# A change to a kernel

A Trainium2 kernel in raw Bass. Each change is traced through the code before it is run; then its result is given, and at the end why.

## The inputs

From the reference program:

~~~python
D_MODEL = 1024
BATCH = 1
SEQ = 128
DEPTH = 1
DEC_BATCH = 1
DEC_SEQ = 512
PAST_LEN = 128
GRID_W = 64
CONV_W = 512
CONV_K = 3
RET_HEADS = 4
RET_DK = 128
RET_DV = 128
RET_W = RET_HEADS * RET_DV
MIX_W = CONV_W + RET_W
IN_COLS = 3 * CONV_W + 2 * RET_HEADS * RET_DK + 2 * RET_W
CHUNK = 128
N_GROUPS = 4
EXPERTS_PER_GROUP = 8
N_EXPERTS = N_GROUPS * EXPERTS_PER_GROUP
TOP_K_INNER = 2
D_EXPERT = 256
ROPE_BASE = 10000.0
EPS = 1e-6
kernel_name = "hybrid_conv_retention_hmoe_diffusion_step"
_drawn_inputs = setup_inputs
def setup_inputs(seed: int = 0) -> dict:
    key = jax.random.key(seed)
    ks = jax.random.split(key, 24)
    f32 = jnp.float32
    nrm = lambda k, shape, s: jax.random.normal(k, shape, f32) * s
    base_decay = jnp.linspace(math.log(1.0 / 32.0), math.log(1.0 / 512.0), RET_HEADS, dtype=f32)
    st_shape = (DEC_BATCH, DEPTH, RET_HEADS, RET_DK, RET_DV)
    return {
        "x_prompt": nrm(ks[0], (BATCH, SEQ, D_MODEL), 1.0),
        "x_sample": nrm(ks[1], (DEC_BATCH, DEC_SEQ, D_MODEL), 1.0),
        "state_ret_fwd": nrm(ks[2], st_shape, 0.5),
        "state_ret_bwd": nrm(ks[3], st_shape, 0.5),
        "c": nrm(ks[4], (DEC_BATCH, D_MODEL), 1.0),
        "c_ctx": nrm(ks[5], (D_MODEL,), 1.0),
        "norm_mix_g": 1.0 + nrm(ks[6], (DEPTH, D_MODEL), 0.02),
        "norm_ffn_g": 1.0 + nrm(ks[7], (DEPTH, D_MODEL), 0.02),
        "w_ada": nrm(ks[8], (DEPTH, D_MODEL, 6 * D_MODEL), 0.5 * D_MODEL ** -0.5),
        "b_ada": nrm(ks[9], (DEPTH, 6 * D_MODEL), 0.02),
        "w_in": nrm(ks[10], (DEPTH, D_MODEL, IN_COLS), D_MODEL ** -0.5),
        "conv_w": nrm(ks[11], (DEPTH, CONV_K, CONV_W), CONV_K ** -0.5),
        "ret_decay_fwd": base_decay[None, :] + nrm(ks[12], (DEPTH, RET_HEADS), 0.01),
        "ret_decay_bwd": base_decay[None, :] + nrm(ks[13], (DEPTH, RET_HEADS), 0.01),
        "w_out": nrm(ks[14], (DEPTH, MIX_W, D_MODEL), MIX_W ** -0.5),
        "w_router_group": nrm(ks[15], (DEPTH, D_MODEL, N_GROUPS), D_MODEL ** -0.5),
        "b_router_group": nrm(ks[16], (DEPTH, N_GROUPS), 0.01),
        "w_router_expert": nrm(ks[17], (DEPTH, D_MODEL, N_EXPERTS), D_MODEL ** -0.5),
        "b_router_expert": nrm(ks[18], (DEPTH, N_EXPERTS), 0.01),
        "w_gate_e": nrm(ks[19], (DEPTH, N_EXPERTS, D_MODEL, D_EXPERT), D_MODEL ** -0.5),
        "w_up_e": nrm(ks[20], (DEPTH, N_EXPERTS, D_MODEL, D_EXPERT), D_MODEL ** -0.5),
        "w_down_e": nrm(ks[21], (DEPTH, N_EXPERTS, D_EXPERT, D_MODEL), D_EXPERT ** -0.5),
        "final_norm_g": 1.0 + nrm(ks[22], (D_MODEL,), 0.02),
    }
def setup_inputs(seed=0):
    import zlib
    import numpy as np
    out = dict(_drawn_inputs(seed))
    spreads = {}
    factors = {'state_ret_fwd': 3.157,
     'state_ret_bwd': 3.066,
     'norm_ffn_g': 4.75,
     'b_router_group': 8.0,
     'b_router_expert': 8.0,
     'final_norm_g': 2.825}
    for name, (base, spread) in spreads.items():
        noise = np.random.default_rng([zlib.crc32(name.encode()), seed]).standard_normal(out[name].shape)
        drawn = base * np.exp(spread * noise) if base else spread * noise
        out[name] = __import__('jax').numpy.asarray(drawn.astype(out[name].dtype))
    for name, factor in factors.items():
        out[name] = (out[name] * factor).astype(out[name].dtype)
    return out
~~~

## The kernel

This version passes the check below. Parts that the changes do not touch are left out, as marked.

~~~python
from contextlib import ExitStack
import numpy as np
import concourse.bass as bass
from concourse import mybir
P = 128
D = 1024
KT = D // P
NT = 5
TOK = NT * P
LAT = TOK - P
GRID_W = 64
CB = 4
HEADS = 4
DH = 128
W = HEADS * DH
SL = 512
EXPERTS = 32
# ... lines 18 to 20 left out
BLK = 64
# ... lines 22 to 27 stand in the diff
SLOT = KT * 2 * DE + 2 * D
ADA_FIRST = 4
ADA_ALL = 12
N_IN = 7
IN_ORDER = (1, 2, 0, 3, 4, 5, 6)
FIRST_EXPERT_ITEM = ADA_ALL + N_IN + 2
# ... lines 34 to 36 left out
FAR = 65536
# ... lines 38 to 41 left out
HALF_TOK = TOK // 2
SLOTS = (3, 0, 1, 2) + (0, 1, 2, 0, 1, 2, 0) + (1, 2, 0, 3, 1, 2, 0, 3) + (1, 2)
E_SLOTS = (0, 3, 1, 2)
CHOICE = (640, 1280)
# ... lines 46 to 51 stand in the diff
ALU = mybir.AluOpType
ACT = mybir.ActivationFunctionType
X = mybir.AxisListType.X
CONSTS = {}
def const_table():
    i = np.arange(P, dtype=np.float64)
    parts = {}
# ... lines 59 to 67 left out
    bc = lambda row: np.repeat(np.asarray(row, np.float64).reshape(1, -1), P, 0)
    parts["desc_group"] = bc(GROUPS - np.arange(GROUPS))
    parts["desc_inner"] = bc(PER_GROUP - np.arange(PER_GROUP))
# ... lines 71 to 76 stand in the diff
    early["fwd_on"] = (i[None, :] >= i[:, None]) * 1.0
# ... lines 78 to 90 left out
    at = 0
# ... lines 92 to 94 left out
    at = 0
# ... lines 96 to 98 left out
    pack = lambda d: np.ascontiguousarray(np.concatenate(list(d.values()), 1).astype(np.float32))
    return pack(parts), pack(early), np.ascontiguousarray(rope.astype(np.float32))
# ... lines 101 to 107 stand in the diff
        def sb(name, shape, dt=F32):
            return ctx.enter_context(nc.sbuf_tensor(name, shape, dt))
        def sem(name):
            return ctx.enter_context(nc.semaphore(name))
        bank = [ctx.enter_context(nc.psum_tensor(f"bank{b}", [P, SL], F32)) for b in range(8)]
# ... lines 113 to 120 left out
        x = sb("x", [P, NT, D])
        xn_lo = over_it("xn_lo", KT * TOK, offset_of(NT * D))[:, :].rearrange("p (k t) -> p k t", k=KT)
# ... lines 123 to 129 stand in the diff
        g_mix = sb("g_mix", [P, KT])
        conv_w = sb("conv_taps", [P, 3, CB])
# ... lines 132 to 134 left out
        tail = [ring[:, s, KT * SL:SLOT] for s in range(NSLOT)]
# ... lines 136 to 145 left out
        arena_a = sb("arena_a", [P, KT * TOK])
# ... lines 147 to 150 left out
        def k(name):
            lo, hi = CONSTS[name]
            return kept[:, lo:hi]
# ... lines 154 to 158 left out
        gate = arena_b[:, 7680:10240].rearrange("p (t n) -> p t n", t=NT)
# ... lines 160 to 166 stand in the diff
        def e(name):
            lo, hi = CONSTS[name]
# ... lines 169 to 178 left out
        xn2 = [arena_a[:, D * ((t + 3) % NT):D * ((t + 3) % NT) + D] for t in range(NT)]
        part = arena_c[:, 0:512]
# ... lines 181 to 186 stand in the diff
        hid = arena_b[:, 9728:10240].rearrange("p (b n) -> p b n", b=2)
# ... lines 188 to 195 stand in the diff
        got = flat[:, 0:2 * NT * D].rearrange("p (t j n) -> p t j n", t=NT, j=2)
        outb = flat[:, 2 * NT * D:(2 * NT + 2) * D].rearrange("p (b n) -> p b n", b=2)
        sq7 = flat[:, (2 * NT + 2) * D:(2 * NT + 3) * D]
        g_fin = arena_a[:, 0:D]
        ring_in = [sem(f"ring_in{s}") for s in range(NSLOT)]
        c_in, kept_in, x_in, small_in = sem("c_in"), sem("kept_in"), sem("x_in"), sem("small_in")
        decay_in, g_mix_in = sem("decay_in"), sem("g_mix_in")
        state_in, gffn_in, gfin_in = sem("state_in"), sem("gffn_in"), sem("gfin_in")
# ... lines 204 to 209 left out
        ssq_done, ms_done, root_done, rstd_done = (sem(n) for n in ("ssq_done", "ms_done", "root_done", "rstd_done"))
        xs_ready, xT_mm, xT_act, xT_dve, xn_act, xn_dve = (sem(n) for n in (
            "xs_ready", "xT_mm", "xT_act", "xT_dve", "xn_act", "xn_dve"))
        xn_hi_ready, xn_lo_ready, w_hi_ready, w_lo_ready, quarter_mm, x_again = (sem(n) for n in (
# ... lines 214 to 220 stand in the diff
        qkT_mm, kT_ev, qT_ev, sc_mm, sm_ready, o_mm = (sem(n) for n in (
            "qkT_mm", "kT_ev", "qT_ev", "sc_mm", "sm_ready", "o_mm"))
        osq_done, oms_done, oroot_done, yr_ready, yT_mm, yT_ev = (sem(n) for n in (
            "osq_done", "oms_done", "oroot_done", "yr_ready", "yT_mm", "yT_ev"))
# ... lines 225 to 237 stand in the diff
        gated, ssq3_done, ms3_done, root3_done, out_ready = (sem(n) for n in (
            "gated", "ssq3_done", "ms3_done", "root3_done", "out_ready"))
        stored = [sem("stored0"), sem("stored1")]
        step = sem("dve_step")
# ... lines 242 to 257 left out
        early_uses = [SLOTS.count(s) for s in range(NSLOT)]
        e_slot = E_SLOTS
# ... lines 260 to 281 left out
        def released(eng, slot, item):
            before = [n for n in range(item) if SLOTS[n] == slot]
            if not before:
                return
            kind, s = items[before[-1]]
            if slot == 3 and len(before) == 1:
                eng.wait_ge(proj_mm, proj_groups(N_IN))
            elif kind == "ada":
                eng.wait_ge(mod_mm, s + 1)
            elif kind == "in":
                eng.wait_ge(w_lo_ready, 4 * (s + 1))
            else:
                eng.wait_ge(wout_mm, 2 * NT - 1 + s)
        block = ctx.enter_context(nc.Block())
        @block.sync
# ... lines 297 to 303 stand in the diff
            def expert_weights(s, gate_src, up_src, down_src):
                sp.dma_start(w_gate(s), gate_src).then_inc(ring_in[s], 16)
                sp.dma_start(w_up(s), up_src).then_inc(ring_in[s], 16)
                sp.dma_start(w_down(s), down_src).then_inc(ring_in[s], 16)
            for n, (kind, s) in enumerate(items):
                released(sp, slot_of(n), n)
                if kind == "ada":
                    src = ada_v[:, :, SL * s:SL * s + SL]
                elif kind == "in":
                    src = win_v[:, :, SL * IN_ORDER[s]:SL * IN_ORDER[s] + SL]
                else:
                    src = wout_v[:, :, SL * s:SL * s + SL]
                sp.dma_start(wide(n), src).then_inc(ring_in[slot_of(n)], 16)
            sp.wait_ge(new_out, 32)
            sp.wait_ge(mod_out, 16 * 4)
            for c in range(4):
                sp.wait_ge(rows_in[c], 16)
# ... lines 321 to 336 stand in the diff
                with sp.Fori(0, count) as m:
                    for j in range(2):
                        sp.wait_ge(down_mm, m * 2 + (EXPERTS - 1 + j))
                        who = sp.value_load(ov_tab[0:1, bass.ds(m * 2 + j, 1)], min_val=0, max_val=EXPERTS - 1)
                        ex = bass.ds(who, 1)
# ... lines 342 to 349 stand in the diff
                dst = y_prompt[0] if t == 0 else y_sample[0, P * (t - 1):P * t, :]
                sp.dma_start(dst, outb[:, t % 2, :]).then_inc(stored[t % 2], 16)
            sp.wait_ge(stored[0], 16 * 3)
            sp.wait_ge(stored[1], 16 * 2)
# ... lines 354 to 360 stand in the diff
                pool.tensor_tensor(as_piece(w_lo[p_ % 2], p_), piece_of(w, p_), as_piece(w_hi[p_ % 2], p_),
                                   ALU.subtract).then_inc(w_lo_ready, 1)
# ... lines 363 to 367 left out
                if p_ == 2:
# ... lines 369 to 373 left out
                    pool.dma_start(b_router[:, GROUPS:], a["b_router_expert"].partition_broadcast(P)).then_inc(small_in, 16)
                if p_ == 3:
                    pool.dma_start(sbk[:, 3, :].rearrange("p (h n) -> p h n", h=HEADS),
# ... lines 377 to 388 stand in the diff
                               state_c[:, d, :].rearrange("p (h n) -> p h n", h=HEADS)).then_inc(new_out, 16)
# ... lines 390 to 400 left out
            pool.dma_start(g_ffn, a["norm_ffn_g"].partition_broadcast(P)).then_inc(gffn_in, 16)
            rows_back(2)
            rows_back(1)
# ... lines 404 to 431 stand in the diff
        @block.scalar
        def _(act):
            act.dma_start(decay[:, 0, 0:4], a["ret_decay_fwd"].partition_broadcast(P)).then_inc(decay_in, 16)
# ... lines 435 to 528 left out
                    last.then_inc(dec_act, 1)
# ... lines 530 to 536 stand in the diff
                    act.wait_ge(sc_mm, t)
# ... lines 538 to 567 left out
            for t in range(NT):
# ... lines 569 to 576 left out
                for half in range(2):
# ... lines 578 to 593 stand in the diff
            def results(n, p_, stored_before):
                act.wait_ge(ht_mm, n + 1)
# ... lines 596 to 631 stand in the diff
            act.wait_ge(routed, 1)
# ... lines 633 to 644 left out
        def _(pe):
# ... lines 646 to 652 stand in the diff
# ... lines 653 to 823 left out
            def ranks(t):
                pe.wait_ge(chosen, t + 1)
                if t >= 1:
                    pe.wait_ge(placed, t)
# ... lines 828 to 833 stand in the diff
# ... lines 834 to 837 left out
# ... lines 838 to 849 stand in the diff
                    if kt % 4 == 3:
                        last.then_inc(xe_mm, 1)
            def gate_up(s, p_, pair, hid_before=None):
                for kt in range(KT):
                    lhs = xeT[:, pair, kt, BLK * p_:BLK * p_ + BLK]
                    pe.matmul(bank[2 + p_][0:BLK, 0:DE], lhs, w_gate(s)[:, kt, :], start=(kt == 0), stop=(kt == KT - 1))
                    if hid_before is not None and kt == KT - 1:
                        pe.wait_ge(hid_done, hid_before)
                    last = pe.matmul(bank[2 + p_][BLK:2 * BLK, 0:DE], lhs, w_up(s)[:, kt, :],
                                     start=(kt == 0), stop=(kt == KT - 1))
                last.then_inc(gu_mm, 1)
            def hidden_T(p_):
                for c in range(2):
                    last = pe.transpose(bank[4 + p_][:, BLK * c:BLK * c + BLK], hid[0:BLK, p_, P * c:P * c + P],
                                        ident[0:BLK, 0:BLK])
                last.then_inc(ht_mm, 1)
            def down(s, p_, hid_next=None):
                for c in range(2):
                    for half in range(2):
                        if hid_next is not None and c == 1 and half == 1:
                            pe.wait_ge(hid_done, hid_next)
# ... lines 871 to 912 stand in the diff
            def then(ins):
                steps[0] += 1
                ins.then_inc(step, 1)
                dve.wait_ge(step, steps[0])
# ... lines 917 to 923 stand in the diff
# ... lines 924 to 935 left out
            pair = lambda b: bank[b][:, 0:2 * KT].rearrange("p (k s) -> p k s", s=2)
# ... lines 937 to 1087 left out
            def over(ap, n):
                return ap.rearrange("p (t a) -> p t a", a=1).broadcast_to([P, ap.shape[1], n])
            def row_over(ap, n):
                return ap.rearrange("p (a m) -> p a m", a=1).broadcast_to([P, n, ap.shape[1]])
# ... lines 1092 to 1095 left out
            choice = lambda j, t: rt[:, CHOICE[j] + 32 * t:CHOICE[j] + 32 * t + 32]
            both = lambda t: rt[:, BOTH + 32 * (t % 2):BOTH + 32 * (t % 2) + 32]
# ... lines 1098 to 1106 stand in the diff
                then(dve.tensor_reduce(best, values, X, ALU.max))
                then(dve.scalar_tensor_tensor(out=tmp, in0=values, scalar=best, in1=desc, op0=ALU.is_equal, op1=ALU.mult))
                then(dve.tensor_reduce(top, tmp, X, ALU.max))
                then(tt(out, tmp, top.broadcast_to(n), ALU.is_equal))
            def choose(t):
# ... lines 1112 to 1125 left out
                tt(both(t), choice(0, t), choice(1, t), ALU.add).then_inc(chosen, 1)
            def place(t):
# ... lines 1128 to 1140 stand in the diff
                    then(dve.memset(before(0), 0.0))
# ... lines 1142 to 1156 left out
                    place(t - 2)
# ... lines 1158 to 1165 stand in the diff
            def hidden(p_):
# ... lines 1167 to 1212 stand in the diff
                then(dve.tensor_scalar(w, e21, 1.0, None, ALU.add))
                then(tt(w, w, gsum, ALU.mult))
# ... lines 1215 to 1220 stand in the diff
                then(dve.tensor_reduce(tab[:, 0:OVB], own, X, ALU.add))
                then(dve.tensor_scalar(tab[:, 0:OVB], tab[:, 0:OVB], float(EXPERTS - 1), None, ALU.min))
                pair_on = rt[:, 2490:2490 + OVB // 2]
                then(tt(pair_on, k("ov_index").rearrange("p (m two) -> p m two", two=2)[:, :, 0],
# ... lines 1225 to 1251 stand in the diff
            def combine(t):
                g0, g1 = got[:, t, 0, :], got[:, t, 1, :]
                dve.wait_ge(got_in[t], 32)
# ... lines 1255 to 1296 left out
~~~

## The check

Each version is built for the chip and then run in the instruction-level simulator with its race detector on. The run must end, and the outputs must be finite and agree with the reference within bounds. A version can fail by a data race, a semaphore race, a deadlock, NaN or inf, wrong values, a read of memory that it has not written, or a refusal by the build. The simulator fills memory that was never written with NaN and refuses most reads of bytes that still belong to an earlier tile. The race detector takes semaphore waits and drains, with what follows from them, as order. Queue order serves between TensorE's matmuls and transposes, except in the row-tile case below; on another engine it does not order a compute instruction's write after an earlier compute instruction's read, whatever the distance. It also counts as data races, when nothing orders them, two engines on one PSUM bank and 32-partition quadrant, reads included; two matmuls from different row tiles of one tiling mode into one bank and quadrant; and two Pool instructions in which different Q7 cores both read or both write the same 16 partitions, the cores being counted from each operand's start partition. A wait on an engine's compute instruction covers its earlier compute instructions. Most reads of SBUF or PSUM bytes last written under another tensor's name are refused, padding included.

## Change 1, to the kernel above

~~~diff
--- before.py
+++ after.py
@@ -22,6 +22,7 @@
 OVB = 22
 MAX_SPLIT = TOK // BLK - 1
 OV_ROW0 = EXPERTS * BLK
+PAIRS = EXPERTS // 2
 ROWS = OV_ROW0 + OVB * BLK
 EPS = 1e-6
 NSLOT = 4
@@ -46,6 +47,7 @@
 RANK = 256
 BEFORE = 1920
 BOTH = 1440
+RANKED = 808
 F32 = mybir.dt.float32
 F32R = mybir.dt.float32r
 I32 = mybir.dt.int32
@@ -71,6 +73,8 @@
     parts["splits"] = bc(BLK * (1 + np.arange(MAX_SPLIT)))
     parts["block_row"] = bc(BLK * np.arange(EXPERTS))
     parts["ov_index"] = bc(np.arange(OVB))
+    parts["slot_index"] = bc(np.arange(BLK))
+    parts["token_tag"] = np.arange(NT)[None, :] * P + i[:, None] + 1
     early = {}
     early["fwd_gap"] = np.maximum(i[None, :] - i[:, None], 0)
     early["bwd_gap"] = np.maximum(i[:, None] - i[None, :], 0)
@@ -101,7 +105,7 @@
 def layer(nc, a, y_prompt, y_sample, new_f, new_b):
     kept_w = a["c_kept"].shape[1]
     early_w = a["c_early"].shape[1]
-    xs_rows = nc.dram_tensor("expert_in_rows", (ROWS, D), F32, kind="Internal").ap()
+    xn2_rows = nc.dram_tensor("expert_in_rows", (TOK, D), F32, kind="Internal").ap()
     mod_rows = nc.dram_tensor("mod_rows", (4, 2, D), F32, kind="Internal").ap()
     y_rows = nc.dram_tensor("expert_out_rows", (ROWS, D), F32, kind="Internal").ap()
     with ExitStack() as ctx:
@@ -123,7 +127,8 @@
         kept = sb("kept", [P, kept_w])
         cs = sb("cs", [P, KT, 32])
         cvec = sb("cvec", [P, 2, KT])
-        b_ada = sb("b_ada_rows", [ADA_ALL, SL])
+        b_ada_all = sb("b_ada_rows", [P, SL])
+        b_ada = b_ada_all[0:ADA_ALL, :]
         modsum = sb("modsum", [P, SL])
         shift = sb("shift", [P, KT, 2])
         scale = sb("scale", [P, KT, 2])
@@ -160,7 +165,6 @@
         xs = arena_b[:, 0:2048].rearrange("p (b n) -> p b n", b=2)
         early = arena_b[:, 2560:2560 + early_w]
         decay_tmp = tail[2][:, 1024:2048].rearrange("p (b h n) -> p b h n", b=2, h=HEADS)
-        zeros = tail[2][:, 0:1024]
         u = arena_c[:, :].rearrange("p (m t) -> p m t", m=CB)
         yconvT = arena_d[:, :].rearrange("p (m t) -> p m t", m=CB)
         rope_tmp = arena_c[:, 0:1024].rearrange("p (b n) -> p b n", b=2)
@@ -181,6 +185,14 @@
         square = arena_c[:, 512:1536]
         g_ffn = arena_c[:, 1536:2560]
         rt = arena_d[:, :]
+        def hit(t, j):
+            n = 2 * t + j
+            return modsum[:, BLK * n:BLK * n + BLK] if n < 8 else b_ada_all[:, BLK * (n - 8):BLK * (n - 8) + BLK]
+        def tagged(t, j):
+            lo = 128 + EXPERTS * (2 * t + j)
+            return b_ada_all[:, lo:lo + EXPERTS]
+        hit_ov = arena_a[:, 1024:1024 + 2 * NT * BLK].rearrange("p (n s) -> p n s", n=2 * NT)
+        tagged_ov = arena_a[:, 1024 + 2 * NT * BLK:1024 + 2 * NT * (BLK + OVB)].rearrange("p (n b) -> p n b", n=2 * NT)
         xe = arena_c[:, 0:2048].rearrange("p (b n) -> p b n", b=2)
         xeT = arena_b[:, 0:2048].rearrange("p (b k s) -> p b k s", b=2, k=KT)
         sgate = arena_b[:, 9216:9728].rearrange("p (b n) -> p b n", b=2)
@@ -188,8 +200,8 @@
         hidT = arena_b[:, 2048:2304].rearrange("p (b c s) -> p b c s", b=2, c=2)
         ysb = arena_b[:, 8192:9216].rearrange("p (b n) -> p b n", b=2)
         posi = sb("posi", [P, NT, 2], I32)
-        pos_own = sb("pos_own", [P, NT, 2], I32)
-        pos_ov = sb("pos_ov", [P, NT, 2], I32)
+        idx = sb("idx", [P, PAIRS], I32)
+        idx_ov = sb("idx_ov", [P, OVB // 2], I32)
         wsel = sb("wsel", [P, NT, 2])
         ov_tab = sb("ov_tab", [P, OVB + 1], I32)
         flat = ring[:, :, :].rearrange("p s n -> p (s n)")
@@ -214,7 +226,6 @@
             "xn_hi_ready", "xn_lo_ready", "w_hi_ready", "w_lo_ready", "quarter_mm", "x_again"))
         dec_e, dec_u, dec_ln, dec_lg, dec_act, dec_done = (sem(n) for n in (
             "dec_e", "dec_u", "dec_ln", "dec_lg", "dec_act", "dec_done"))
-        zero_set, zero_out = sem("zero_set"), sem("zero_out")
         proj_mm, conv_c_ev, conv_h_ev, conv_b_ev = (sem(n) for n in ("proj_mm", "conv_c_ev", "conv_h_ev", "conv_b_ev"))
         qkvg_ev, rope_done = sem("qkvg_ev"), sem("rope_done")
         kd_ready, st_mm, st_ready, new_out = sem("kd_ready"), sem("st_mm"), sem("st_ready"), sem("new_out")
@@ -225,13 +236,14 @@
         wout_mm, x1_ready = sem("wout_mm"), sem("x1_ready")
         ssq2_done, ms2_done, root2_done, xn2_ready, xn2T_mm, xn2T_ev, rt_mm, lg_ready = (sem(n) for n in (
             "ssq2_done", "ms2_done", "root2_done", "xn2_ready", "xn2T_mm", "xn2T_ev", "rt_mm", "lg_ready"))
-        exp_in, exp_out, chosen, rank_mm, placed, routed, xs_out, ov_out, ov_done = (sem(n) for n in (
-            "exp_in", "exp_out", "chosen", "rank_mm", "placed", "routed", "xs_out", "ov_out", "ov_done"))
+        exp_in, exp_out, chosen, rank_mm, placed, routed, xs_out = (sem(n) for n in (
+            "exp_in", "exp_out", "chosen", "rank_mm", "placed", "routed", "xs_out"))
+        slot_mm, idx_ready, ov_slot_mm, idx_ov_ready = (sem(n) for n in ("slot_mm", "idx_ready", "ov_slot_mm", "idx_ov_ready"))
         xe_in = [sem("xe_in0"), sem("xe_in1")]
         xe_mm, xe_ready, gu_mm, silu_done, hid_done, ht_mm, ht_ready, down_mm, y_ev = (sem(n) for n in (
             "xe_mm", "xe_ready", "gu_mm", "silu_done", "hid_done", "ht_mm", "ht_ready", "down_mm", "y_ev"))
         y_out = [sem("y_out0"), sem("y_out1")]
-        y_all = sem("y_all")
+        y_all, ov_got = sem("y_all"), sem("ov_got")
         got_in = [sem(f"got_in{t}") for t in range(NT)]
         part0_ready = sem("part0_ready")
         x2_ready = [sem(f"x2_ready{t}") for t in range(NT)]
@@ -297,7 +309,7 @@
         def _(sp):
             sp.dma_start(cvec[:, 0, :], a["c_ctx"].rearrange("(p k) -> p k", k=KT)).then_inc(c_in, 16)
             sp.dma_start(cvec[:, 1, :], a["c"][0].rearrange("(p k) -> p k", k=KT)).then_inc(c_in, 16)
-            sp.dma_start(b_ada[:, :], a["b_ada"].rearrange("a (s n) -> (a s) n", n=SL)).then_inc(c_in, 16)
+            sp.dma_start(b_ada, a["b_ada"].rearrange("a (s n) -> (a s) n", n=SL)).then_inc(c_in, 16)
             sp.dma_start(kept[:, :], a["c_kept"]).then_inc(kept_in, 16)
             sp.dma_start(x[:, 0, :], a["x_prompt"][0]).then_inc(x_in, 16)
             sp.dma_start(x[:, 1:, :], a["x_sample"][0].rearrange("(t p) n -> p t n", p=P)).then_inc(x_in, 16)
@@ -321,16 +333,12 @@
             gv = a["w_gate_e"][0].rearrange("e (p k) n -> e p k n", k=KT)
             uv = a["w_up_e"][0].rearrange("e (p k) n -> e p k n", k=KT)
             dv = a["w_down_e"][0].rearrange("e (p h) n -> e p h n", h=2)
-            for j in range(NSLOT):
-                released(sp, e_slot[j], FIRST_EXPERT_ITEM)
-                expert_weights(e_slot[j], gv[j], uv[j], dv[j])
-            with sp.Fori(1, EXPERTS // NSLOT) as i:
-                for j in range(NSLOT):
-                    sp.wait_ge(down_mm, i * NSLOT + (j + 1 - NSLOT))
-                    ex = bass.ds(i * NSLOT + j, 1)
-                    expert_weights(e_slot[j], gv[ex].rearrange("e p k n -> (e p) k n"),
-                                   uv[ex].rearrange("e p k n -> (e p) k n"),
-                                   dv[ex].rearrange("e p h n -> (e p) h n"))
+            for n in range(EXPERTS):
+                if n < NSLOT:
+                    released(sp, e_slot[n], FIRST_EXPERT_ITEM)
+                else:
+                    sp.wait_ge(down_mm, n - NSLOT + 1)
+                expert_weights(e_slot[n % NSLOT], gv[n], uv[n], dv[n])
             sp.wait_ge(routed, 1)
             count = sp.value_load(ov_tab[0:1, OVB:OVB + 1], min_val=0, max_val=OVB // 2 - 1)
             with sp.If(count > 0):
@@ -342,8 +350,8 @@
                         expert_weights(e_slot[j], gv[ex].rearrange("e p k n -> (e p) k n"),
                                        uv[ex].rearrange("e p k n -> (e p) k n"),
                                        dv[ex].rearrange("e p h n -> (e p) h n"))
-            sp.wait_ge(y_out[0], count * 32 + 32 * (1 + EXPERTS // 2))
-            sp.wait_ge(y_out[1], count * 32 + 32 * (1 + EXPERTS // 2))
+            sp.wait_ge(y_out[0], count * 32 + 16 * EXPERTS)
+            sp.wait_ge(y_out[1], count * 32 + 16 * EXPERTS)
             sp.sem_inc(y_all, 1)
             for t in range(NT):
                 sp.wait_ge(out_ready, t + 1)
@@ -354,7 +362,6 @@
         @block.gpsimd
         def _(pool):
             pool.dma_start(g_mix[:, :], a["norm_mix_g"][0].rearrange("(p k) -> p k", k=KT)).then_inc(g_mix_in, 16)
-            pool.wait_ge(zero_set, 1)
             for p_ in range(PIECES):
                 pool.wait_ge(w_hi_ready, p_ + 1)
                 w = wide(ADA_FIRST + p_ // 4)
@@ -377,12 +384,6 @@
                                    a["state_ret_bwd"][0, 0].rearrange("h d e -> d h e")).then_inc(state_in, 16)
                     pool.dma_start(sfw.rearrange("p (h n) -> p h n", h=HEADS),
                                    a["state_ret_fwd"][0, 0].rearrange("h d e -> d h e")).then_inc(state_in, 16)
-                if p_ == 5:
-                    zin = zeros.rearrange("p (a n) -> p a n", a=1)
-                    pool.dma_start(xs_rows.rearrange("(a p) n -> p a n", p=P),
-                                   zin.broadcast_to([P, ROWS // P, D])).then_inc(zero_out, 16)
-                    pool.dma_start(y_rows[OV_ROW0:, :].rearrange("(a p) n -> p a n", p=P),
-                                   zin.broadcast_to([P, OVB * BLK // P, D])).then_inc(zero_out, 16)
             pool.wait_ge(st_ready, 5)
             for d, dst in enumerate((new_f, new_b)):
                 pool.dma_start(dst[0, 0].rearrange("h d e -> d h e"),
@@ -404,28 +405,42 @@
             mod_rows_out(3)
             pool.wait_ge(mod_out, 16 * 4)
             rows_back(3)
-            pool.wait_ge(zero_out, 32)
             for t in range(NT):
-                pool.wait_ge(placed, t + 1)
-                for j in range(2):
-                    pool.indirect_dma_start(xs_rows, bass.IndirectOffsetOnAxis(ap=pos_own[:, t, j:j + 1], axis=0),
-                                            xn2[t], None, bounds_check=OV_ROW0 - 1, oob_is_err=False).then_inc(xs_out, 16)
+                pool.wait_ge(xn2_ready, t + 1)
+                pool.dma_start(xn2_rows[P * t:P * t + P, :], xn2[t]).then_inc(xs_out, 16)
+            def gather_rows(p_, column):
+                pool.indirect_dma_start(xe[:, p_, :], None, xn2_rows, bass.IndirectOffsetOnAxis(ap=column, axis=0),
+                                        bounds_check=TOK - 1, oob_is_err=False).then_inc(xe_in[p_], 16)
+            pool.wait_ge(xs_out, 16 * NT)
+            pool.wait_ge(ssq2_done, NT)
+            pool.wait_ge(xn2_ready, NT)
+            pool.wait_ge(idx_ready, 1)
+            for q_ in range(PAIRS):
+                if q_ >= 2:
+                    pool.wait_ge(xe_mm, 2 * (q_ - 1))
+                gather_rows(q_ % 2, idx[:, q_:q_ + 1])
+            pool.dma_start(g_fin, a["final_norm_g"].partition_broadcast(P)).then_inc(gfin_in, 16)
             pool.wait_ge(routed, 1)
             count = pool.value_load(ov_tab[0:1, OVB:OVB + 1], min_val=0, max_val=OVB // 2 - 1)
             with pool.If(count > 0):
+                pool.wait_ge(idx_ov_ready, 1)
+                for m in range(OVB // 2 - 1):
+                    with pool.If(count > m):
+                        pool.wait_ge(xe_mm, 2 * PAIRS + 2 * m)
+                        gather_rows(0, idx_ov[:, m:m + 1])
+                pool.wait_ge(idx_ov_ready, 1)
+            def result_rows_in(t, j, src, last_row):
+                return pool.indirect_dma_start(got[:, t, j, :], None, src, bass.IndirectOffsetOnAxis(ap=posi[:, t, j:j + 1], axis=0),
+                                               bounds_check=last_row, oob_is_err=False)
+            pool.wait_ge(y_all, 1)
+            with pool.If(count > 0):
                 for t in range(NT):
                     for j in range(2):
-                        pool.indirect_dma_start(xs_rows, bass.IndirectOffsetOnAxis(ap=pos_ov[:, t, j:j + 1], axis=0),
-                                                xn2[t], None, bounds_check=ROWS - 1, oob_is_err=False).then_inc(ov_out, 16)
-                pool.wait_ge(ov_out, 16 * 2 * NT)
-            pool.sem_inc(ov_done, 1)
-            pool.wait_ge(xs_out, 16 * 2 * NT)
-            pool.dma_start(g_fin, a["final_norm_g"].partition_broadcast(P)).then_inc(gfin_in, 16)
-            pool.wait_ge(y_all, 1)
+                        result_rows_in(t, j, y_rows, ROWS - 1).then_inc(ov_got, 16)
+                pool.wait_ge(ov_got, 16 * 2 * NT)
             for t in range(NT):
                 for j in range(2):
-                    pool.indirect_dma_start(got[:, t, j, :], None, y_rows,
-                                            bass.IndirectOffsetOnAxis(ap=posi[:, t, j:j + 1], axis=0)).then_inc(got_in[t], 16)
+                    result_rows_in(t, j, y_rows[0:OV_ROW0, :], OV_ROW0 - 1).then_inc(got_in[t], 16)
             for n, t in enumerate(POOL_SUMS):
                 pool.wait_ge(gated, n + 1)
                 pool.tensor_tensor(x[:, t, :], x[:, t, :], got[:, t, 0, :], ALU.add).then_inc(x2_ready[t], 1)
@@ -530,7 +545,6 @@
             act.wait_ge(proj_mm, proj_groups(N_IN))
             act.dma_start(x[:, 0, :], a["x_prompt"][0]).then_inc(x_again, 16)
             act.dma_start(x[:, 1:, :], a["x_sample"][0].rearrange("(t p) n -> p t n", p=P)).then_inc(x_again, 16)
-            act.wait_ge(zero_out, 32)
             def keys_T(t):
                 act.wait_ge(qkT_mm, t + 1)
                 if t >= 1:
@@ -578,16 +592,6 @@
                     act.wait_ge(xn2T_mm, 2 * t + half + 1)
                     act.activation(xn2T[:, t % 2, 4 * half:4 * half + 4, :],
                                    bank[4 + half][:, :].rearrange("p (k t) -> p k t", k=4), ACT.Copy).then_inc(xn2T_ev, 1)
-            def load_rows(p_, at):
-                act.dma_start(xe[:, p_, :], xs_rows[bass.ds(at, P), :]).then_inc(xe_in[p_], 16)
-            act.sem_inc(y_out[0], 32)
-            act.sem_inc(y_out[1], 32)
-            act.sem_inc(y_ev, 2)
-            act.wait_ge(xs_out, 16 * 2 * NT)
-            act.wait_ge(ssq2_done, NT)
-            act.wait_ge(xn2_ready, NT)
-            for n in range(2):
-                act.dma_start(xe[:, n, :], xs_rows[P * n:P * n + P, :]).then_inc(xe_in[n], 16)
             def silu(n, p_):
                 act.wait_ge(gu_mm, n + 1)
                 act.activation(sgate[BLK:2 * BLK, p_, :], bank[2 + p_][0:BLK, 0:DE], ACT.Silu).then_inc(silu_done, 1)
@@ -596,36 +600,26 @@
                 act.activation(hidT[:, p_, :, :], bank[4 + p_][:, 0:2 * BLK].rearrange("p (c s) -> p c s", c=2),
                                ACT.Copy).then_inc(ht_ready, 1)
                 act.wait_ge(down_mm, n + 1)
-                act.wait_ge(y_out[p_], stored_before)
+                if not isinstance(n, int) or n >= 2:
+                    act.wait_ge(y_out[p_], stored_before)
                 act.activation(ysb[:, p_, :], bank[6 + p_][:, :], ACT.Copy).then_inc(y_ev, 1)
-                act.wait_ge(y_ev, n + 3)
+                act.wait_ge(y_ev, n + 1)
                 for half in range(2):
-                    act.dma_start(y_rows[bass.ds(n * BLK, BLK), SL * half:SL * half + SL],
+                    act.dma_start(y_rows[slice(n * BLK, n * BLK + BLK) if isinstance(n, int) else bass.ds(n * BLK, BLK), SL * half:SL * half + SL],
                                   ysb[BLK * half:BLK * half + BLK, p_, :]).then_inc(y_out[p_], 16)
             act.wait_ge(exp_in, 1)
             act.activation(rt[:, 40:60], rt[:, 20:40], ACT.Exp)
             act.activation(rt[:, 65:70], rt[:, 60:65], ACT.Exp).then_inc(exp_out, 1)
-            with act.Fori(0, EXPERTS // NSLOT) as i:
-                for j in range(NSLOT):
-                    n = i * NSLOT + j
-                    silu(n, j % 2)
-                    if j == 2:
-                        act.wait_ge(ov_done, 1)
-                    if j % 2 == 0:
-                        load_rows(j // 2, n * BLK + 2 * P)
-                    results(n, j % 2, i * (32 * NSLOT // 2) + 32 * (1 + j // 2))
+            for n in range(EXPERTS):
+                silu(n, n % 2)
+                results(n, n % 2, 32 * (n // 2))
             act.wait_ge(routed, 1)
             count = act.value_load(ov_tab[0:1, OVB:OVB + 1], min_val=0, max_val=OVB // 2 - 1)
             with act.If(count > 0):
                 with act.Fori(0, count) as m:
-                    act.wait_ge(xe_mm, m * 2 + (EXPERTS + 2))
-                    load_rows(0, m * P + (EXPERTS // 2 + 1) * P)
                     for j in range(2):
                         silu(m * 2 + (EXPERTS + j), j)
-                    for j in range(2):
-                        results(m * 2 + (EXPERTS + j), j, m * 32 + 32 * (1 + EXPERTS // 2))
-            act.wait_ge(xe_in[0], 16 * (EXPERTS // 4 + 1))
-            act.wait_ge(xe_in[1], 16 * (EXPERTS // 4 + 1))
+                        results(m * 2 + (EXPERTS + j), j, m * 32 + 16 * EXPERTS)
             def first_part(t):
                 act.wait_ge(got_in[t], 32)
                 act.activation(got[:, t, 0, :], got[:, t, 0, :], ACT.Copy, scale=wsel[:, t, 0:1]).then_inc(part0_ready, 1)
@@ -646,7 +640,7 @@
             def mod_slice(s, item, out):
                 landed(pe, item)
                 w = wide(item)
-                pe.matmul(out[0:32, :], k("sel_bias")[0:ADA_ALL, 32 * s:32 * s + 32], b_ada[:, :], start=True, stop=False)
+                pe.matmul(out[0:32, :], k("sel_bias")[0:ADA_ALL, 32 * s:32 * s + 32], b_ada, start=True, stop=False)
                 for kt in range(KT):
                     j = kt % 4
                     last = pe.matmul(out[32 * j:32 * j + 32, :], cs[:, kt, :], w[:, kt, :],
@@ -828,6 +822,15 @@
                 both = rt[:, BOTH + EXPERTS * (t % 2):BOTH + EXPERTS * (t % 2) + EXPERTS]
                 pe.matmul(bank[7][:, 0:32], k("before"), both, start=True, stop=True)
                 pe.matmul(bank[7][:, 32:64], k("ones").broadcast_to([P, P]), both, start=True, stop=True).then_inc(rank_mm, 1)
+            def slots(t):
+                pe.wait_ge(placed, t + 1)
+                cols = slice(64 + PAIRS * t, 64 + PAIRS * t + PAIRS)
+                for j in range(2):
+                    mine = tagged(t, j).rearrange("p (e two) -> p two e", two=2)
+                    for half in range(2):
+                        last = pe.matmul(bank[7][BLK * half:BLK * half + BLK, cols], hit(t, j), mine[:, half, :],
+                                         start=(j == 0), stop=(j == 1))
+                last.then_inc(slot_mm, 1)
             pe.wait_ge(small_in, 16 * 8)
             for t in range(NT):
                 project(t, 0)
@@ -838,12 +841,17 @@
                 project(t, 1)
                 if 1 <= t < NT - 1:
                     router(t - 1)
+                if t >= 3:
+                    slots(t - 3)
                 if t >= 2:
                     ranks(t - 2)
             router_T(NT - 1)
+            slots(NT - 3)
             ranks(NT - 2)
             router(NT - 1)
+            slots(NT - 2)
             ranks(NT - 1)
+            slots(NT - 1)
             def rows_T(p_, tiles):
                 for kt in tiles:
                     last = pe.transpose(bank[kt // 4][:, P * (kt % 4):P * (kt % 4) + P], xe[:, p_, P * kt:P * kt + P], ident)
@@ -871,42 +879,51 @@
                         last = pe.matmul(bank[6 + p_][BLK * half:BLK * half + BLK, :], hidT[:, p_, c, :],
                                          w_down(s)[:, c, SL * half:SL * half + SL], start=(c == 0), stop=(c == 1))
                 last.then_inc(down_mm, 1)
-            pe.wait_ge(placed, NT)
             pe.wait_ge(xe_in[0], 16)
             rows_T(0, range(KT))
-            with pe.Fori(0, EXPERTS // NSLOT) as i:
-                for j in range(NSLOT):
-                    n = i * NSLOT + j
-                    s, p_, pair = e_slot[j], j % 2, j // 2
-                    pe.wait_ge(ring_in[s], i * 48 + (16 * early_uses[s] + 48))
-                    pe.wait_ge(xe_ready, i * NSLOT + 2 * (pair + 1))
-                    pe.wait_ge(hid_done, n + 1)
-                    gate_up(s, p_, pair)
-                    pe.wait_ge(xe_in[1 - pair], i * 16 + 16 * (1 + pair))
+            for n in range(EXPERTS):
+                s, p_, pair = e_slot[n % NSLOT], n % 2, (n // 2) % 2
+                pe.wait_ge(ring_in[s], 16 * early_uses[s] + 48 * (n // NSLOT + 1))
+                pe.wait_ge(xe_ready, 2 * (n // 2) + 2)
+                if n >= 2:
+                    pe.wait_ge(hid_done, n - 1)
+                gate_up(s, p_, pair)
+                more = n // 2 + 1 < PAIRS
+                if more:
+                    pe.wait_ge(xe_in[1 - pair], 16 * ((n // 2 + 1) // 2 + 1))
                     rows_T(1 - pair, range(4 * p_, 4 * p_ + 3))
-                    pe.wait_ge(hid_done, n + 3)
+                pe.wait_ge(hid_done, n + 1)
+                if more:
                     rows_T(1 - pair, range(4 * p_ + 3, 4 * p_ + 4))
-                    hidden_T(p_)
-                    pe.wait_ge(ht_ready, n + 1)
-                    pe.wait_ge(y_ev, n + 1)
-                    down(s, p_)
+                hidden_T(p_)
+                pe.wait_ge(ht_ready, n + 1)
+                if n >= 2:
+                    pe.wait_ge(y_ev, n - 1)
+                down(s, p_)
             pe.wait_ge(routed, 1)
             count = pe.value_load(ov_tab[0:1, OVB:OVB + 1], min_val=0, max_val=OVB // 2 - 1)
             with pe.If(count > 0):
+                pe.wait_ge(ht_ready, EXPERTS)
+                for n in range(2 * NT):
+                    mine = tagged_ov[:, n, :].rearrange("p (m two) -> p two m", two=2)
+                    for half in range(2):
+                        last = pe.matmul(bank[4][BLK * half:BLK * half + BLK, 0:OVB // 2], hit_ov[:, n, :], mine[:, half, :],
+                                         start=(n == 0), stop=(n == 2 * NT - 1))
+                last.then_inc(ov_slot_mm, 1)
+                pe.wait_ge(idx_ov_ready, 1)
                 with pe.Fori(0, count) as m:
+                    pe.wait_ge(xe_in[0], m * 16 + 16 * (PAIRS // 2 + 1))
+                    rows_T(0, range(KT))
+                    pe.wait_ge(xe_ready, m * 2 + (2 * PAIRS + 2))
                     for j in range(2):
                         s = e_slot[j]
                         pe.wait_ge(ring_in[s], m * 48 + (16 * early_uses[s] + 48 * (EXPERTS // NSLOT + 1)))
-                        if j == 0:
-                            pe.wait_ge(xe_ready, m * 2 + (EXPERTS + 2))
-                        gate_up(s, j, 0, None if j == 0 else m * 2 + (EXPERTS + 3))
+                        gate_up(s, j, 0, None if j == 0 else m * 2 + (EXPERTS + 1))
                     for j in range(2):
                         hidden_T(j)
                         pe.wait_ge(ht_ready, m * 2 + (EXPERTS + 1 + j))
-                        pe.wait_ge(y_ev, m * 2 + (EXPERTS + 1 + j))
-                        down(e_slot[j], j, m * 2 + (EXPERTS + 4) if j == 0 else None)
-                    pe.wait_ge(xe_in[0], m * 16 + 16 * (EXPERTS // 4 + 2))
-                    rows_T(0, range(KT))
+                        pe.wait_ge(y_ev, m * 2 + (EXPERTS - 1 + j))
+                        down(e_slot[j], j, m * 2 + (EXPERTS + 2) if j == 0 else None)
         @block.vector
         def _(dve):
             steps = [0]
@@ -917,7 +934,6 @@
             def tt(out, in0, in1, op):
                 return dve.tensor_tensor(out, in0, in1, op)
             dve.memset(cs[:, :, :], 0.0).then_inc(cs_zero, 1)
-            dve.memset(zeros, 0.0).then_inc(zero_set, 1)
             dve.wait_ge(ssq_done, NT)
             dve.tensor_scalar(stat[:, 1, :], stat[:, 0, :], 1.0 / D, EPS, ALU.mult, ALU.add).then_inc(ms_done, 1)
             dve.wait_ge(root_done, 1)
@@ -1098,9 +1114,7 @@
             rank = lambda t: rt[:, RANK + 32 * t:RANK + 32 * t + 32]
             before = lambda t: rt[:, BEFORE + 32 * t:BEFORE + 32 * t + 32]
             spread = rt[:, 200:232].rearrange("p (g j) -> p g j", g=GROUPS)
-            own_row = rt[:, 800:832]
-            far = rt[:, 832:864]
-            posf = rt[:, 864:866]
+            ranked = lambda t, j: rt[:, RANKED + 2 * t + j:RANKED + 2 * t + j + 1]
             def first_max(values, desc, best, out):
                 n = [P, values.shape[1]]
                 tmp = eq4 if n[1] == GROUPS else eq8
@@ -1128,13 +1142,12 @@
                 dve.wait_ge(rank_mm, t + 1)
                 then(tt(rank(t), bank[7][:, 0:32], before(t), ALU.add))
                 then(tt(before(t + 1), bank[7][:, 32:64], before(t), ALU.add))
-                then(dve.tensor_scalar(far, rank(t), float(BLK), float(FAR), ALU.is_ge, ALU.mult))
-                then(tt(own_row, rank(t), k("block_row"), ALU.add))
-                then(tt(own_row, own_row, far, ALU.add))
                 for j in range(2):
-                    then(tt(spread.rearrange("p g j -> p (g j)"), choice(j, t), own_row, ALU.mult))
-                    then(dve.tensor_reduce(posf[:, j:j + 1], spread.rearrange("p g j -> p (g j)"), X, ALU.add))
-                dve.tensor_copy(pos_own[:, t, :], posf).then_inc(placed, 1)
+                    then(tt(spread.rearrange("p g j -> p (g j)"), choice(j, t), rank(t), ALU.mult))
+                    then(dve.tensor_reduce(ranked(t, j), spread.rearrange("p g j -> p (g j)"), X, ALU.add))
+                    dve.tensor_scalar(hit(t, j), k("slot_index"), ranked(t, j), None, ALU.is_equal)
+                    last = dve.tensor_scalar(tagged(t, j), choice(j, t), k("token_tag")[:, t:t + 1], None, ALU.mult)
+                last.then_inc(placed, 1)
             for t in range(NT):
                 residual(t, 0)
                 if t == 2:
@@ -1158,8 +1171,13 @@
             place(NT - 2)
             choose(NT - 1)
             place(NT - 1)
-            dve.sem_inc(hid_done, 2)
-            dve.wait_ge(placed, NT)
+            def row_table():
+                dve.wait_ge(slot_mm, NT)
+                token, none = rt[:, 2522:2538], rt[:, 2538:2554]
+                then(dve.tensor_reduce(token, bank[7][:, 64:64 + PAIRS * NT].rearrange("p (t q) -> p q t", t=NT), X, ALU.add))
+                then(dve.tensor_scalar(none, token, 0.0, float(FAR), ALU.is_equal, ALU.mult))
+                dve.scalar_tensor_tensor(out=idx[:, :], in0=token, scalar=-1.0, in1=none, op0=ALU.add,
+                                         op1=ALU.add).then_inc(idx_ready, 1)
             def rows_evacuate(pair, half):
                 dve.tensor_copy(xeT[:, pair, 4 * half:4 * half + 4, :],
                                 bank[half][:, :].rearrange("p (k s) -> p k s", k=4)).then_inc(xe_ready, 1)
@@ -1167,46 +1185,57 @@
                 tt(hid[0:BLK, p_, :].rearrange("p (c q) -> p q c", c=2),
                    sgate[BLK:2 * BLK, p_, :].rearrange("p (q c) -> p q c", c=2),
                    bank[2 + p_][BLK:2 * BLK, 0:DE].rearrange("p (q c) -> p q c", c=2), ALU.mult).then_inc(hid_done, 1)
-            def overflow_rows():
-                flat2 = lambda lo: rt[:, lo:lo + NT * EXPERTS]
-                total = before(NT)
-                nov = rt[:, 1824:1856]
+            flat2 = lambda lo: rt[:, lo:lo + NT * EXPERTS]
+            te = lambda r: r.rearrange("p (t e) -> p t e", t=NT)
+            nov, jump = rt[:, 1824:1856], rt[:, 1856:1888]
+            run = [rt[:, 1728:1776], rt[:, 1776:1824]]
+            ends = run[1][:, 16:48]
+            scratch = rt[:, 2272:2432]
+            pos2 = rt[:, 2440:2450].rearrange("p (t j) -> p t j", j=2)
+            start2 = rt[:, 2450:2460].rearrange("p (t j) -> p t j", j=2)
+            per = lambda lo: rt[:, lo:lo + 2 * NT]
+            def overflow_counts():
                 grid = rt[:, BOTH:BOTH + EXPERTS * MAX_SPLIT].rearrange("p (e m) -> p e m", e=EXPERTS)
-                tt(rt[:, 60:65], rt[:, 170:175], rt[:, 165:170], ALU.subtract).then_inc(exp_in, 1)
-                then(tt(grid, over(total, MAX_SPLIT), row_over(k("splits"), EXPERTS), ALU.is_gt))
+                then(tt(grid, over(before(NT), MAX_SPLIT), row_over(k("splits"), EXPERTS), ALU.is_gt))
                 then(dve.tensor_reduce(nov, grid, X, ALU.add))
-                run = [rt[:, 1728:1776], rt[:, 1776:1824]]
                 then(dve.memset(rt[:, 1728:1824], 0.0))
                 then(dve.tensor_copy(run[0][:, 16:48], nov))
                 cur = 0
                 for hop in (1, 2, 4, 8, 16):
                     then(tt(run[1 - cur][:, 16:48], run[cur][:, 16:48], run[cur][:, 16 - hop:48 - hop], ALU.add))
                     cur = 1 - cur
-                ends = run[cur][:, 16:48]
-                jump = rt[:, 1856:1888]
                 then(tt(jump, ends, nov, ALU.subtract))
+                for j in range(2):
+                    then(tt(te(scratch), te(flat2(CHOICE[j])), row_over(jump, NT), ALU.mult))
+                    then(dve.tensor_reduce(start2[:, :, j], te(scratch), X, ALU.add))
+            def result_rows():
+                beyond, row = rt[:, 2112:2272], flat2(RANK)
                 then(dve.tensor_scalar(jump, jump, float(BLK), float(OV_ROW0 - BLK), ALU.mult, ALU.add))
                 then(tt(jump, jump, k("block_row"), ALU.subtract))
-                beyond, row = rt[:, 2112:2272], flat2(RANK)
-                te = lambda r: r.rearrange("p (t e) -> p t e", t=NT)
                 then(dve.tensor_scalar(beyond, row, float(BLK), None, ALU.is_ge))
                 then(tt(te(row), te(row), row_over(k("block_row"), NT), ALU.add))
-                then(tt(te(rt[:, 2272:2432]), te(beyond), row_over(jump, NT), ALU.mult))
-                then(tt(row, row, rt[:, 2272:2432], ALU.add))
-                then(dve.tensor_scalar(beyond, beyond, float(-FAR), float(FAR), ALU.mult, ALU.add))
-                then(tt(beyond, beyond, row, ALU.add))
-                pos2 = rt[:, 2440:2450].rearrange("p (t j) -> p t j", j=2)
-                pos3 = rt[:, 2450:2460].rearrange("p (t j) -> p t j", j=2)
+                then(tt(te(scratch), te(beyond), row_over(jump, NT), ALU.mult))
+                then(tt(row, row, scratch, ALU.add))
                 for j in range(2):
                     sel = flat2(CHOICE[j])
-                    then(tt(rt[:, 2272:2432], sel, beyond, ALU.mult))
-                    then(dve.tensor_reduce(pos3[:, :, j], te(rt[:, 2272:2432]), X, ALU.add))
                     then(tt(sel, sel, row, ALU.mult))
                     then(dve.tensor_reduce(pos2[:, :, j], te(sel), X, ALU.add))
                 then(dve.tensor_copy(posi[:, :, :], pos2))
-                then(dve.tensor_copy(pos_ov[:, :, :], pos3))
-                return ends
-            def weights_and_table(ends):
+            def overflow_slots():
+                mine, past, place_in, block_no = rt[:, RANKED:RANKED + 2 * NT], per(1100), per(1110), per(1120)
+                grid = rt[:, 1130:1130 + 2 * NT * MAX_SPLIT].rearrange("p (n m) -> p n m", m=MAX_SPLIT)
+                dve.wait_ge(xs_out, 16 * NT)
+                then(tt(grid, over(mine, MAX_SPLIT), row_over(k("splits"), 2 * NT), ALU.is_ge))
+                then(dve.tensor_reduce(past, grid, X, ALU.add))
+                then(dve.scalar_tensor_tensor(out=place_in, in0=past, scalar=float(-BLK), in1=mine, op0=ALU.mult, op1=ALU.add))
+                then(dve.scalar_tensor_tensor(out=block_no, in0=rt[:, 2450:2460], scalar=-1.0, in1=past, op0=ALU.add, op1=ALU.add))
+                then(dve.tensor_scalar(past, past, 0.0, float(-FAR), ALU.is_equal, ALU.mult))
+                then(tt(block_no, block_no, past, ALU.add))
+                then(tt(hit_ov, row_over(k("slot_index"), 2 * NT), over(place_in, BLK), ALU.is_equal))
+                then(tt(tagged_ov, row_over(k("ov_index"), 2 * NT), over(block_no, OVB), ALU.is_equal))
+                then(tt(tagged_ov.rearrange("p (t j) b -> p t (j b)", t=NT), tagged_ov.rearrange("p (t j) b -> p t (j b)", t=NT),
+                        over(k("token_tag"), 2 * OVB), ALU.mult))
+            def weights():
                 dve.wait_ge(exp_out, 1)
                 gsum, e21, w = rt[:, 0:5], rt[:, 65:70], rt[:, 5:10]
                 then(dve.tensor_reduce(gsum, rt[:, 40:60].rearrange("p (t g) -> p t g", t=NT), X, ALU.add))
@@ -1215,6 +1244,7 @@
                 then(dve.reciprocal(w, w))
                 then(dve.tensor_copy(wsel[:, :, 0], w))
                 then(tt(wsel[:, :, 1], w, e21, ALU.mult))
+            def block_table():
                 tab = rt[:, 2464:2465 + OVB]
                 own = rt[:, 500:500 + OVB * EXPERTS].rearrange("p (b e) -> p b e", b=OVB)
                 then(tt(own, row_over(ends, OVB), over(k("ov_index"), EXPERTS), ALU.is_le))
@@ -1225,27 +1255,42 @@
                         ends[:, EXPERTS - 1:EXPERTS].broadcast_to([P, OVB // 2]), ALU.is_lt))
                 then(dve.tensor_reduce(tab[:, OVB:OVB + 1], pair_on, X, ALU.add))
                 dve.tensor_copy(ov_tab[:, :], tab).then_inc(routed, 1)
-            ends = overflow_rows()
+            row_table()
+            tt(rt[:, 60:65], rt[:, 170:175], rt[:, 165:170], ALU.subtract).then_inc(exp_in, 1)
             for half in range(2):
                 dve.wait_ge(xe_mm, half + 1)
                 rows_evacuate(0, half)
-            weights_and_table(ends)
-            with dve.Fori(0, EXPERTS // NSLOT) as i:
-                for j in range(NSLOT):
-                    n = i * NSLOT + j
-                    dve.wait_ge(silu_done, n + 1)
-                    hidden(j % 2)
+            for n in range(EXPERTS):
+                dve.wait_ge(silu_done, n + 1)
+                hidden(n % 2)
+                if n // 2 + 1 < PAIRS:
                     dve.wait_ge(xe_mm, n + 3)
-                    rows_evacuate(1 - j // 2, j % 2)
+                    rows_evacuate((n // 2 + 1) % 2, n % 2)
+                if n == 0:
+                    overflow_counts()
+                elif n == 1:
+                    result_rows()
+                elif n == 2:
+                    overflow_slots()
+                elif n == 3:
+                    weights()
+                elif n == 4:
+                    block_table()
             count = dve.value_load(ov_tab[0:1, OVB:OVB + 1], min_val=0, max_val=OVB // 2 - 1)
             with dve.If(count > 0):
+                dve.wait_ge(ov_slot_mm, 1)
+                token, none = rt[:, 0:OVB // 2], rt[:, 16:16 + OVB // 2]
+                then(dve.tensor_copy(token, bank[4][:, 0:OVB // 2]))
+                then(dve.tensor_scalar(none, token, 0.0, float(FAR), ALU.is_equal, ALU.mult))
+                dve.scalar_tensor_tensor(out=idx_ov[:, :], in0=token, scalar=-1.0, in1=none, op0=ALU.add,
+                                         op1=ALU.add).then_inc(idx_ov_ready, 1)
                 with dve.Fori(0, count) as m:
+                    for half in range(2):
+                        dve.wait_ge(xe_mm, m * 2 + (2 * PAIRS + 1 + half))
+                        rows_evacuate(0, half)
                     for j in range(2):
                         dve.wait_ge(silu_done, m * 2 + (EXPERTS + 1 + j))
                         hidden(j)
-                    for half in range(2):
-                        dve.wait_ge(xe_mm, m * 2 + (EXPERTS + 3 + half))
-                        rows_evacuate(0, half)
             dve.wait_ge(gfin_in, 16)
             dve.wait_ge(rows_in[3], 16)
             dve.wait_ge(routed, 1)
~~~

### Trace

1. Hunks in order.
- Constants: `PAIRS` = 16, `RANKED` = 808, and the tables `slot_index` [P,64] and `token_tag` [P,5].
- DRAM: `xs_rows` [ROWS,D] becomes `xn2_rows` [640,D].
- SBUF: `b_ada_rows` grows to 128 partitions; views `hit`, `tagged`, `hit_ov`, `tagged_ov`; `idx` and `idx_ov` replace `pos_own` and `pos_ov`; `zeros` is removed.
- Semaphores: `zero_set`, `zero_out`, `ov_out`, `ov_done` go; `slot_mm`, `idx_ready`, `ov_slot_mm`, `idx_ov_ready`, `ov_got` come.
- SP: the expert loop is unrolled, with new `y_out` totals.
- Pool: token rows are stored, then gathered per pair; results are gathered with bounds.
- ACT: the biases on `y_out` and `y_ev` and `load_rows` go; the overflow `results` moves inside the `j` loop.
- PE: `slots` in bank 7, expert loop unrolled, overflow reordered.
- DVE: `place` makes hits and tags; `row_table`; the overflow arithmetic is spread over experts 0 to 4.

2. Space and names. `kept` grows 276 B per partition. `b_ada_rows` already reserved its 2 KiB on every partition, and the two index tables add 108 B against 80 B removed. `hit` for n<8 fills `modsum` 0:512; n=8,9 fill `b_ada_all` 0:128; `tagged` ends at 128+320=448. All are written by DVE before PE reads them, under those names. PE's bias matmuls belong to the earlier phase. The readers of `modsum`, and the source of `mod_rows_out`, are not printed.

3. Can `slots` meet DVE on bank 7? PE order is ranks0, slots0, ranks1, slots1, ranks2, slots2, ranks3, slots3, ranks4, slots4. `slots(t)` has `pe.wait_ge(placed, t + 1)`, after both DVE reads of `place(t)`; `place(t+1)` needs `rank_mm` from the later `ranks(t+1)`. No overlap remains among these.

4. Accumulation in `slots`. j=0 starts on partitions 0-63 and on 64-127, j=1 accumulates on each. The Trainium skill's PSUM page says `first_mm` clears bits over the bank and the quadrants written, not data. The two halves are different quadrants, and `ranks` intervenes only between finished groups, so columns 64:144 survive. Output is [64,16] per half, a legal column tile on all 128 rows. Whether a hidden `project` writes bank 7 is left out.

5. `row_table` waits `slot_mm` 5, which is five `slots`. Tags run 1..640 and each slot has at most one owner. Empty gives 0-1+65536 = 65535, beyond `TOK - 1`, so it is skipped. `rt` 2522:2554 lies inside 2560 and apart from `tab` (2464:2487) and `pair_on` (2490:2501).

6. Are skipped `xe` rows unwritten? `xe` is `arena_c` 0:2048, which `part`, `square` and `g_ffn` cover under the same tensor. Pool waits `ssq2_done`, `xn2_ready` and `idx_ready` first. The rows hold finite stale data, each token column is independent, and their `y_rows` are named by no `posi`.

7. Pair traffic. q=2 waits `xe_mm` 2, after pair 0's two increments; q=15 waits 28, after pair 13. PE at n=0 waits `xe_in[1]` 16, at n=2 `xe_in[0]` 32, at n=28 `xe_in[1]` 16·8=128, the eighth gather there. One gather per semaphore is outstanding, because its successor waits for that buffer's transposes.

8. Expert loop. n=0: `xe_ready` 2, gate_up in bank 2, transposes into bank 0, `hid_done` 1, down in bank 6. n=2: `hid_done` 1 frees bank 2, `y_ev` 1 frees bank 6, ACT waits `y_out[0]` 32, the two stores of n=0. n=31: `hid_done` 30, `y_ev` 30, `y_out[1]` 480 = 15·32. DVE waits `xe_mm` n+3, so 3 at n=0 and 32 at n=29. Bank 7 is rewritten at n=1, long after `idx_ready`, which PE inherits through `xe_in[0]`. `placed` and the old bias on `hid_done` are covered by that same chain.

9. Removed zeroing. ACT's `zero_out` wait guarded the zero source in `tail[2]`, and that source goes too; Pool's stood before the scatters into the zeroed `xs_rows`, which go as well. `y_rows` overflow blocks need no zeros: if `count` is 0 every `posi` is below 2048 and the bounded gather fills all of `got`. Unused scratch is not read.

10. DVE scratch. `ends = run[1]`: five hops end in buffer 1. `start2` is taken before `result_rows` changes CHOICE. `own` 500:1204 overwrites CHOICE[0], `RANKED` and 1100:1204 only at n=4, after `overflow_slots` at n=2. `then` separates the dependent steps. `hit_ov` and `tagged_ov` cover `arena_a` 1024:1884, that is `xn2[4]`; `dve.wait_ge(xs_out, 16 * NT)` ends the stores, and PE's transposes precede `slot_mm`. `g_fin` is 0:1024.

11. Overflow, m=0. ACT now runs silu(32), then results(32), which holds `act.wait_ge(down_mm, n + 1)` = 33, and only then silu(33). PE's `down(e_slot[0], 0, 34)` executes `pe.wait_ge(hid_done, 34)` before its last matmul, and only then raises `down_mm` to 33. `hid_done` 34 needs DVE's hidden of 33, which waits `silu_done` 34, behind results(32). This is a closed cycle: any run with `count > 0` hangs.

12. Is `count > 0` on these inputs? It needs an expert with more than 64 of 1280 assignments; the mean is 40. Binomial spread is about sqrt(640·(1/16)·(15/16)) = 6.1. A shared offset comes from the modulation shift (about 0.3) and router bias (0.08), against token logits of about 4.75 because `norm_ffn_g` is scaled by 4.75. That is near 0.065 of a deviation, some 7% per choice; column correlations add a few percent, so about 4 tokens more. Together the deviation is about 7.5, and 65 stands more than three deviations out. Over 32 experts an overflow is possible at several percent, not expected. The hidden reference lines make this approximate.

13. With `count` 0, SP waits `y_out` 512 on each parity = 16 experts · 32, met exactly. Pool waits `y_all`, then issues ten gathers, 32 per `got_in[t]`. `routed` comes from `block_table` at n=4, so no engine waits behind a missing increment.

14. Weighing. The only fault established is the ACT/PE cycle in the overflow branch, certain if entered, but the drawn loads probably leave it unentered. On the common path the riskiest new access is `slots` in bank 7 beside DVE's rank reads, closed by `pe.wait_ge(placed, t + 1)`. The unseen `modsum` readers remain a small risk. The forecast is a pass, with a hang as the main alternative.

Verdict before the run: it passes the check (chance of passing: 64 in 100).

### Result

The version deadlocked.

~~~text
DeadlockException: Deadlock detected!
simulate(): machine quiescent with 15 timeline(s) still parked — deadlock:
  Core 0: DVE waits for an instruction of its own.
  The program has branches, so an instruction said to be still to come may never run.
  Core 0: DVE is stuck at I-5453 (TensorTensor, kernel.py:935): dve_step (Sem225) is 245 and must be >= 247. DV
~~~

## Trying a fix

DVE waits for `dve_step` 247 and finds 245; the message breaks off after that. `then` counts `steps[0]` while the program is built, but its increment happens only if the instruction runs. Change 1 put two `then` calls, the copy into `token` and the `none` arithmetic, inside `with dve.If(count > 0)`. With `count` 0 both are skipped: 244 real increments precede the branch, the first `then` after it (likely in left-out lines) makes 245, yet its wait expects 247. Step 13 missed this. The repair can order the two writes without touching `step`. `ov_slot_mm` serves: nothing else printed waits on it, and DVE raises it only after its own wait for 1. No other printed branch holds a `then`.

~~~diff
--- before.py
+++ after.py
@@ -1281,6 +1281,8 @@
                 dve.wait_ge(ov_slot_mm, 1)
                 token, none = rt[:, 0:OVB // 2], rt[:, 16:16 + OVB // 2]
-                then(dve.tensor_copy(token, bank[4][:, 0:OVB // 2]))
-                then(dve.tensor_scalar(none, token, 0.0, float(FAR), ALU.is_equal, ALU.mult))
+                dve.tensor_copy(token, bank[4][:, 0:OVB // 2]).then_inc(ov_slot_mm, 1)
+                dve.wait_ge(ov_slot_mm, 2)
+                dve.tensor_scalar(none, token, 0.0, float(FAR), ALU.is_equal, ALU.mult).then_inc(ov_slot_mm, 1)
+                dve.wait_ge(ov_slot_mm, 3)
                 dve.scalar_tensor_tensor(out=idx_ov[:, :], in0=token, scalar=-1.0, in1=none, op0=ALU.add,
                                          op1=ALU.add).then_inc(idx_ov_ready, 1)
~~~

Whether or not the branch runs, `step` now agrees with `steps[0]`, so the waits after it are met. Inside, counts 2 and 3 follow PE's increment to 1, and no semaphore is added. The missing two increments also show that `count` is 0, so the ACT and PE cycle of step 11 stays unentered here, though it remains a fault of the overflow path. A race or wrong value hidden behind the hang, for instance at unseen `modsum` readers, is the main risk. Chance of passing: 83 in 100.

The patched version passed the check.

The run confirms that the hang is gone on these inputs and that no second fault shows there; the patched version was not run on a chip. The patch cures the fault and gives up no overlap: its two waits order what `then` ordered. With `count` 0 the run skips the patched lines, so counts 2 and 3 on `ov_slot_mm` are read from the code, not tested. The cycle of step 11 still needs mending.

## Why change 1 failed

A wait for a semaphore value counted in Python must be able to reach that value on every path the chip can take to it; too few increments hang it, and too many can let it pass early. This follows from the code of `then`: Python runs `steps[0] += 1` once while the program is built, and the chip adds to `step` only if the instruction executes.

Before the change, the printed `dve.If(count > 0)` held no `then`; the overflow arithmetic stood outside it and always ran. A chip would hang too: the Trainium skill's page on debugging hangs names unsatisfiable semaphore waits as a cause.

The trace in hindsight. Step 10 missed it first: "`then` separates the dependent steps" holds where the calls run, but the step did not compare the helper's build-time count with a branch that may not run. No step visited `then(dve.tensor_copy(token, bank[4][:, 0:OVB // 2]))` under `dve.If`. Step 13 then walked the `count` 0 path and concluded, falsely, that no engine waits behind a missing increment.

Step 12's estimate that the branch is probably not entered agrees with the gap of two, and that is the path that fails.

Step 10 also misnames a buffer: `arena_a` 1024:1884 lies in `xn2[3]`, since (3 + 3) % 5 = 1. The wait on all five stores still covers it.

Step 11's cycle recounts correctly: `down_mm` 33, `hid_done` 34, `silu_done` 34.

To carry over. When a helper that counts semaphore steps in Python is called inside a runtime `If` or loop, compare its build-time count with the increments on each path: the skipped as well as the taken one, and every number of passes through the loop.
